# A change to a kernel

A Trainium2 kernel in Tile. Each change is traced through the code before it is run; then its result is given, and at the end why.

## The inputs

From the reference program:

~~~python
D_MODEL = 1024
BATCH = 1
SEQ = 256
DEPTH = 2
HEAD_DIM = 64
RET_DIM = D_MODEL // 4
RET_HEADS = RET_DIM // HEAD_DIM
RET_CHUNK = 128
SSD_DIM = D_MODEL // 2
SSD_HEADS = SSD_DIM // HEAD_DIM
SSD_GROUPS = 2
SSD_STATE = 64
SSD_CONV = 4
SSD_CHUNK = 128
SSD_CONV_DIM = SSD_DIM + 2 * SSD_GROUPS * SSD_STATE
SWA_DIM = D_MODEL // 4
SWA_HEADS = SWA_DIM // HEAD_DIM
SWA_KV_HEADS = 2
SWA_KV_DIM = SWA_KV_HEADS * HEAD_DIM
WINDOW = 128
REL_BUCKETS = 32
REL_MAX_DIST = WINDOW
MIX_DIM = RET_DIM + SSD_DIM + SWA_DIM
IN_SIZES = (RET_DIM, RET_DIM, RET_DIM, RET_DIM,
            SSD_DIM, SSD_CONV_DIM, SSD_HEADS,
            SWA_DIM, SWA_KV_DIM, SWA_KV_DIM)
IN_DIM = sum(IN_SIZES)
D_FF = 2816
N_EXPERTS = 8
TOP_K = 2
D_FF_EXPERT = 3584
N_DENSE = (DEPTH + 1) // 2
N_MOE = DEPTH // 2
DEEPNORM_ALPHA = (2 * DEPTH) ** 0.25
DEEPNORM_BETA = (8 * DEPTH) ** -0.25
LN_EPS = 1e-5
kernel_name = 'hybrid_ret_ssd_swa_moe_deepnorm_adaln'
~~~

The reference program's inputs, by name, type and shape:

~~~text
x: float32 [1, 256, 1024]
c: float32 [1, 1024]
positions: int32 [1, 256]
rel_bias: float32 [32, 4]
w_ada: float32 [2, 1024, 6144]
b_ada: float32 [2, 6144]
w_in: float32 [2, 1024, 2824]
w_out: float32 [2, 1024, 1024]
conv_w: float32 [2, 4, 768]
conv_b: float32 [2, 768]
dt_bias: float32 [2, 8]
a_log: float32 [2, 8]
d_skip: float32 [2, 8]
ssd_norm_w: float32 [2, 512]
sinks: float32 [2, 4]
ln_g: float32 [2, 2, 1024]
ln_b: float32 [2, 2, 1024]
ffn_w_gate: float32 [1, 1024, 2816]
ffn_w_up: float32 [1, 1024, 2816]
ffn_w_down: float32 [1, 2816, 1024]
router_w: float32 [1, 1024, 8]
router_b: float32 [1, 8]
expert_w_gate: float32 [1, 8, 1024, 3584]
expert_w_up: float32 [1, 8, 1024, 3584]
expert_w_down: float32 [1, 8, 3584, 1024]
~~~

## The kernel

This version passes the check below. Parts that the changes do not touch are left out, as marked.

~~~python
import itertools
import math
from collections import deque
from contextlib import ExitStack, contextmanager
import numpy as np
import concourse.bass as bass
import concourse.tile as tile
from concourse import mybir
from concourse._compat import with_exitstack
F32 = mybir.dt.float32
F32R = mybir.dt.float32r
I32 = mybir.dt.int32
# ... lines 13 to 16 left out
P = 128
D = 1024
NK = 8
T = 256
N_EXP = 8
FF_STEPS = 11
EX_STEPS = 7
ALPHA = 4.0 ** 0.25
EPS = 1e-5
NEG = -1e30
ORDERED = {mybir.EngineType.PE, mybir.EngineType.DVE, mybir.EngineType.Activation}
W_HALVES = 5
# ... lines 29 to 37 left out
N_BIG = 4
FIRST_AHEAD = False
ORDER = 28 * "BS"
SMALL = 64
PAIR_AT = (2, 4, 9, 25)
# ... lines 43 to 50 left out
    off, at = {}, 0
# ... lines 52 to 61 left out
def _constants():
# ... lines 63 to 65 left out
    parts["ident"] = np.eye(P, dtype=f)
# ... lines 67 to 79 left out
    own = np.where(i[None, :] <= i[:, None], 0.0, NEG).astype(f)
    prev = np.where(i[None, :] > i[:, None], 0.0, NEG).astype(f)
    parts["swamask"] = np.concatenate([prev, own], 1)
    parts["iota"] = np.broadcast_to(i.astype(f)[None], (P, P))
    parts["iota64"] = np.broadcast_to((i % 64).astype(f)[None], (P, P))
    parts["first"] = np.broadcast_to(np.where(np.arange(8) == 0, 1e6 if FIRST_AHEAD else 0.0, -np.arange(8.0)).astype(f)[None], (P, 8))
# ... lines 86 to 90 left out
    mixer = {k: parts.pop(k) for k in ("decayT", "dq", "swamask")}
# ... lines 92 to 127 left out
def _layout(a):
# ... lines 129 to 131 left out
    rows = []
    for l in range(2):
        rows += [a["b_ada"][l][2048:3072], a["b_ada"][l][5120:6144]]
        rows += [a["ln_g"][l, 0], a["ln_b"][l, 0], a["ln_g"][l, 1], a["ln_b"][l, 1]]
    out["rows"] = np.ascontiguousarray(np.stack(rows))
# ... lines 137 to 142 left out
    for l in range(2):
        w = a["w_in"][l]
        aq = w[:, C_AQ:C_AK].reshape(D, 2, 2, 64).transpose(0, 2, 1, 3).reshape(D, 256)
        cm.append(_kblocks(np.concatenate([w[:, C_XBC:C_DT], aq], 1), 4, 512))
        ak.append(_kblocks(w[:, C_AK:C_AV], 8, 128)[0, 0])
        tm.append(_kblocks(w[:, 0:1024], 4, 512))
        zw = np.concatenate([w[:, C_Z:C_XBC], w[:, C_DT:C_AQ], w[:, C_AV:]], 1)
        zz.append(_kblocks(zw, 4, 324))
# ... lines 151 to 156 left out
    ex = np.empty((N_EXP, EX_STEPS, 6, P, 2048), np.float32)
    for e in range(N_EXP):
        ex[e, :, 0:2] = _kblocks(a["expert_w_gate"][0, e], 4, 512)
        ex[e, :, 2:4] = _kblocks(a["expert_w_up"][0, e], 4, 512)
        ex[e, :, 4:6] = _kblocks(a["expert_w_down"][0, e], 2, 1024)[0].reshape(EX_STEPS, 2, P, 2048)
    out["wexp"] = ex.reshape(N_EXP * EX_STEPS * 6, P, 2048)
    return out, (coff, moff), poff
@with_exitstack
def block_stack_kernel(ctx: ExitStack, tc: tile.TileContext, I, out, coff, poff, cap=P):
    nc = tc.nc
    MULT, ADD, SUB, MAX = ALU.mult, ALU.add, ALU.subtract, ALU.max
    keep = ctx.enter_context(tc.tile_pool(name="keep", bufs=1))
    ring = ctx.enter_context(tc.tile_pool(name="ring", bufs=4))
    wpool = ctx.enter_context(tc.tile_pool(name="wsplit", bufs=W_HALVES))
    work = ctx.enter_context(tc.tile_pool(name="work", bufs=2))
# ... lines 172 to 174 left out
    psC = ctx.enter_context(tc.tile_pool(name="psC", bufs=1, space=bass.MemoryType.PSUM))
    def bankA():
        return psA.tile([P, 512], F32, tag="A", name="A")
    def bankB():
        return psB.tile([P, 512], F32, tag="B", name="B")
    def bankC():
        return psC.tile([P, 512], F32, tag="C", name="C")
# ... lines 182 to 186 left out
    mixc = work.tile([P, 2048], F32, tag="mixc", name="mixc", bufs=1)
# ... lines 188 to 196 left out
    ident, mle, mgt = C("ident"), C("mle"), C("mgt")
    crep = W("crep").rearrange("p (k m) -> p k m", k=NK)
    def slab(tag, name):
        return work.tile([P, 2048], F32, tag=tag, name=name, bufs=1)
    def tokens(tag, name):
        return slab(tag, name).rearrange("p (t d) -> p t d", t=2)
    x_tok = tokens("xa", "x_tok")
    xT = slab("xb", "xT").rearrange("p (k t) -> p k t", k=NK)
    raws = deque([lambda: ring.tile([P, 2048], F32, tag="raw", name="raw")] * 4)
    wpools = deque([wpool] * W_HALVES)
    last = {}
    def more_w(name, n=2):
        scope = tc.tile_pool(name=name, bufs=n)
        pool = scope.__enter__()
        wpools.extend([pool] * n)
        return pool, scope
    def less_w(pool, scope=None):
        while pool in wpools:
            wpools.remove(pool)
        if scope is not None:
            scope.__exit__(None, None, None)
    def raw_slot(pool):
        return lambda: pool.tile([P, 2048], F32, tag="raw", name="raw")
    def load(src, n=2048, pieces=1):
        raw = raws[0]()
        raws.rotate(-1)
        for i in range(pieces):
            s = slice(n // pieces * i, n // pieces * (i + 1))
            last["load"] = nc.sync.dma_start(out=raw[:, s], in_=src[:, s])
        return raw
    class Halves:
        def __init__(self, tiles, m):
            self.tiles, self.m = tiles, m
        def __getitem__(self, at):
            s = at[1]
            i = s.start // self.m
            return self.tiles[i][:, s.start - i * self.m:s.stop - i * self.m]
    def split(src, n=2048, cuts=1):
        return split_raw(load(src, n), n, cuts)
    def split_half(pool, raw, i, n=2048, cuts=1, eng=nc.vector):
        w = pool.tile([P, 2, 1024], F32R, tag="raw", name="w")
# ... lines 238 to 240 left out
        for at in range(0, h, m):
            s, r = slice(at, at + m), raw[:, h * i + at:h * i + at + m]
# ... lines 243 to 245 left out
    def split_raw(raw, n=2048, cuts=1):
        ws = []
        for i in range(2):
            ws.append(split_half(wpools[0], raw, i, n, cuts))
            wpools.rotate(-1)
        return [Halves(w, n // 2) for w in zip(*ws)]
    class Feed:
# ... lines 253 to 255 left out
        def fill(self, n):
            while True:
                if not self.half:
                    if not self.items or (kind := self.items[0][0]) == "r" and self.n["r"] >= BLOCKS_AHEAD \
                            or kind == "w" and self.n["w"] >= n:
                        return
                    src, pieces = self.items.popleft()[1:]
                    raw = load(src(), pieces=pieces)
                    if kind == "r":
                        self.ready.append((kind, raw))
                        self.n["r"] += 1
                    else:
                        self.half.extend([(raw, 0), (raw, 1)])
                elif self.n["w"] < n:
                    self.ready.append(("w", split_half(wpool, *self.half.popleft())))
                    self.n["w"] += 1
                else:
                    return
        def take(self):
            self.fill(W_HALVES)
# ... lines 276 to 278 left out
    def mm3(ps, a1, a2, b1, b2, start, stop, **kw):
        nc.tensor.matmul(ps, lhsT=a1, rhs=b1, start=start, stop=False, **kw)
        nc.tensor.matmul(ps, lhsT=a1, rhs=b2, start=False, stop=False, **kw)
        last["mm"] = nc.tensor.matmul(ps, lhsT=a2, rhs=b1, start=False, stop=stop, **kw)
    modc = [keep.tile([P, 48], F32, name=f"modc{l}") for l in range(2)]
    def ada_load(l, b):
        raw = ada_pool.tile([P, 2048], F32, tag="ada", name="ada")
        nc.sync.dma_start(out=raw, in_=I["wada"][l, b])
        return raw
    def ada_sum(l, b, bank):
        raw = ada_load(l, b).rearrange("p (k n) -> p k n", k=NK)
        part = ada_pool.tile([P, 256], F32, tag="part", name="part")
        nc.vector.tensor_scalar(part, raw[:, 0, :], crep[:, 0, 0:1], None, op0=MULT)
        for k in range(1, NK):
            nc.vector.scalar_tensor_tensor(part, raw[:, k, :], crep[:, k, 0:1], part, op0=MULT, op1=ADD)
        return bank(), part, C("one")
    def ada_part(l, b, bank, raw=None):
        raw = (ada_load(l, b) if raw is None else raw).rearrange("p (k n) -> p k n", k=NK)
        ps = bank()
        for r in range(2):
            for q in range(4):
                k = 4 * r + q
                nc.tensor.matmul(ps[32 * q:32 * q + 32, 0:256], lhsT=crep[:, k, :], rhs=raw[:, k, :],
                                 start=(r == 0), stop=(r == 1))
        part = ada_pool.tile([P, 256], F32, tag="part", name="part")
        nc.scalar.copy(part, ps[:, 0:256])
# ... lines 305 to 313 left out
    def ada_cols(l, b, on_dve=False):
        ada_emit(l, b, *(ada_sum if on_dve else ada_part)(l, b, bankC))
    def row_load(g, i):
        nc.sync.dma_start(out=g, in_=I["rows"][i:i + 1, :].to_broadcast([P, D]))
        return g
    def gate_tile(part_i):
        if part_i == 0:
            last["pair"] = tokens("pair", "ga")
            return last["pair"][:, 0, :]
        return work.tile([P, D], F32, tag="row", name="gf", bufs=1)
    def ada_rows(l, part_i):
        g = row_load(gate_tile(part_i), 6 * l + part_i)
        for j in range(4):
            ps, part, sel = ada_part(l, (8 if part_i == 0 else 20) + j, bankC)
            nc.tensor.matmul(ps[:, 256:512], lhsT=sel.to_broadcast([P, P]), rhs=part, start=True, stop=True)
            s = slice(256 * j, 256 * j + 256)
            nc.vector.scalar_tensor_tensor(g[:, s], ps[:, 256:512], 1.0, g[:, s], op0=ADD, op1=ADD)
        return g
    def row_products(cols, j, ps):
        for c in range(4):
            nc.tensor.matmul(ps[:, c * P:(c + 1) * P], lhsT=cols[:, 4 * j + c:4 * j + c + 1].to_broadcast([P, P]),
                             rhs=ident, start=True, stop=True)
    def row_evacuate(g, j, ps, scale=1.0):
        nc.scalar.activation(g[:, 512 * j:512 * j + 512], ps, AF.Copy, scale=scale)
    def row_half(g, cols, j, scale=1.0):
        ps = bankC()
        row_products(cols, j, ps)
        row_evacuate(g, j, ps, scale)
# ... lines 342 to 348 left out
    h1 = work.tile([P, NK, T], F32R, tag="h1", name="h1", bufs=1)
    h2 = work.tile([P, NK, T], F32R, tag="h2", name="h2", bufs=1)
    def make_ht(hp, t, R, ac):
        ts = slice(t * P, t * P + P)
        for k4, ht in enumerate(h_rows(hp, t, R, ac)):
            ks = slice(4 * k4, 4 * k4 + 4)
            ia = nc.scalar.copy(h1[:, ks, ts], ht)
            iv = nc.vector.tensor_tensor(h2[:, ks, ts], ht, h1[:, ks, ts].bitcast(F32), op=SUB)
        tail[:] = [ia, iv]
    def h_rows(hp, t, R, ac):
        hts = []
        for k4 in range(2):
            ps = bankB().rearrange("p (c n) -> p c n", c=4)
            for c in range(4):
                k = 4 * k4 + c
                nc.tensor.transpose(ps[:, c, :], R[:, t, k * P:(k + 1) * P], ident)
            ht = hp(k4) if callable(hp) else hp.tile([P, 4, P], F32, tag="h32", name="h32", bufs=4)
            for c in range(4):
                k = 4 * k4 + c
                sc, sh = ac[:, 0, k:k + 1], ac[:, 1, k:k + 1]
                if k4 == 0 or t == 0:
                    nc.scalar.activation(ht[:, c, :], ps[:, c, :], AF.Identity, scale=sc, bias=sh)
                else:
                    nc.vector.tensor_scalar(ht[:, c, :], ps[:, c, :], sc, sh, op0=MULT, op1=ADD)
            hts.append(ht)
# ... lines 374 to 376 left out
    def behind(*what):
        with ExitStack() as st:
            for ins in what or tail:
                st.enter_context(tc.issue_after(ins.ins))
            yield
    def make_h(hp, k, src, sc, sh):
        nc.scalar.activation(h1[:, k, :], src, AF.Identity, scale=sc, bias=sh)
        t = hp.tile([P, T], F32, tag="h32", name="h32", bufs=2)
        nc.vector.tensor_scalar(t, src, sc, sh, op0=MULT, op1=ADD)
# ... lines 386 to 410 left out
    def bias_table():
        scr = dram.tile([4, P, P], F32, name="relscr")
        ps = bankB().rearrange("p (h m) -> p h m", h=4)
# ... lines 414 to 416 left out
        rr = work.tile([P, 4, P], F32, tag="row", name="rr", bufs=1)
# ... lines 418 to 428 left out
    def norm_stats(t, acc, g, xold, R):
        st = work.tile([P, 2, 6], F32, tag="st", name="st")
        for j in range(2):
            s = slice(512 * j, 512 * j + 512)
            nc.vector.tensor_tensor(R[:, t, s], acc[j], g[:, s], op=MULT)
            nc.vector.scalar_tensor_tensor(R[:, t, s], xold[:, t, s], ALPHA, R[:, t, s], op0=MULT, op1=ADD)
            nc.vector.bn_stats(st[:, j, :], R[:, t, s])
        return row_scale(st)
    def row_scale(st):
        ag = work.tile([P, 2], F32, tag="ag", name="ag")
        nc.vector.bn_aggr(ag, st.rearrange("p a b -> p (a b)"))
        rs = work.tile([P, 3], F32, tag="rs", name="rs")
        nc.vector.tensor_scalar(rs[:, 1:2], ag[:, 1:2], EPS, None, op0=ADD)
        nc.vector.tensor_scalar(rs[:, 2:3], ag[:, 0:1], -1.0, None, op0=MULT)
        rsqrt(rs[:, 0:1], rs[:, 1:2])
        nc.gpsimd.tensor_tensor(rs[:, 1:2], rs[:, 2:3], rs[:, 0:1], op=MULT)
        return rs
# ... lines 446 to 449 left out
    def next_h(hp, g, xold, R, cols, ahead):
        def follow(t, acc):
            rs = norm_stats(t, acc, g, xold, R)
            if t == 0:
                norm_scale(0, R, rs)
            else:
                ac = cols()
# ... lines 457 to 465 left out
    def affine_rows(R, l, j):
        rows = tokens("pair", "gb")
# ... lines 468 to 470 left out
    def affine_cols(l, j, lm, base):
        ac = work.tile([P, 2, NK], F32, tag="ac", name="ac")
# ... lines 473 to 477 left out
    def tm_products(ps, w, kh, tiles, n, part=(0, 4), ends=(0, NK - 1)):
# ... lines 479 to 486 left out
    def cm_products(ps, w, kh, part=(0, 4)):
# ... lines 488 to 492 left out
    def mixers(l, fill, zw, quads):
        with tc.tile_pool(name=f"mix{l}", bufs=2) as mp:
            def t1(name, shape):
                return mp.tile(shape, F32, tag="t1", name=name, bufs=6)
            def t2(name, shape=None):
                return mp.tile(shape or [P, 512], F32, tag="t2", name=name, bufs=13)
            def t4(name, shape):
                return mp.tile(shape, F32, tag="t4", name=name, bufs=4)
# ... lines 501 to 536 left out
            def convolve(quad, pairs):
                for i in pairs:
                    ps = quad[i % 2]
                    v = t2("cv", [P, 2, T])
                    for c in range(2):
                        ch = 2 * i + c
                        nc.scalar.activation(v[:, c, :], ps[:, c, :], AF.Identity, scale=cw[:, ch, 3:4],
                                             bias=W(f"cb{l}")[:, ch:ch + 1])
# ... lines 545 to 650 left out
            def rotate():
# ... lines 652 to 655 left out
                for t in range(2):
                    src = ra[t].rearrange("p (h a d) -> p h a d", h=8, a=2)
# ... lines 658 to 727 left out
            def retain():
# ... lines 729 to 753 left out
                gs = mp.tile([P, 4, 8], F32, tag="gs", name="gs", bufs=1)
# ... lines 755 to 766 left out
            def attend():
                nonlocal yw
                pw = bankC()
                for t, lg, nb in ((0, lg0, 1), (1, lg1, 2)):
                    pt = t2("pT", [P, 4, P]) if t == 0 else t4("pT", [P, 8, P])
# ... lines 772 to 812 left out
            def small_mix(y, k0):
                yt = y.rearrange("p (t h) d -> p t (h d)", t=2)
# ... lines 815 to 831 left out
    def out_proj(l, between, norm):
        acc = [[bankA(), bankA()] for _ in range(2)]
# ... lines 834 to 856 left out
    def dense_ffn(pre, first, between, norm):
        acc = [[bankA(), bankA()] for _ in range(2)]
        with tc.tile_pool(name="ffn", bufs=2) as fp:
# ... lines 860 to 915 left out
    def route(hp, feed, late, R, ac, g, xold):
        def small(name, dt=F32):
            return work.tile([P, 2, 8], dt, tag=name, name=name, bufs=1)
        lg, mx, fx, s1, s2, S, gate = (small(n) for n in ("lg", "mx", "fx", "sa", "sb", "S", "gate"))
# ... lines 920 to 956 left out
        def follow(t, acc):
            rs = norm_stats(t, acc, g, xold, R)
# ... lines 959 to 962 left out
            xs.append(work.tile([P, 2, D], F32R, tag="h1", name="x1", bufs=1))
            xs.append(work.tile([P, 2, D], F32R, tag="h2", name="x2", bufs=1))
# ... lines 965 to 980 left out
        ps, total = cps
        nc.tensor.matmul(ps[:, 8:16], lhsT=mle, rhs=S[:, 1, :], start=False, stop=True)
        nc.tensor.matmul(total[:, 0:8], lhsT=ones, rhs=S[:, 1, :], start=False, stop=True)
        sv = work.tile([P, 2, 8], F32, tag="sv", name="sv", bufs=1)
        svf, Sf = sv.rearrange("p t e -> p (t e)"), S.rearrange("p t e -> p (t e)")
        nc.vector.tensor_tensor(svf, ps[:, 0:16], Sf, op=MULT)
        nc.vector.tensor_scalar(svf, svf, -1.0, None, op0=ADD)
        def square(name):
            return work.tile([P, 8, 8], F32, tag=name, name=name, bufs=1)
        def row(name, dt=F32):
            return work.tile([P, 8], dt, tag=name, name=name, bufs=1)
        key, rank, off, offi = row("key"), row("rank"), row("off"), row("offi", I32)
        above, at = square("above"), square("at")
        nc.vector.scalar_tensor_tensor(key, total[:, 0:8], 8.0, C("first"), op0=MULT, op1=ADD)
        nc.vector.tensor_tensor(above, key[:, None, :].to_broadcast([P, 8, 8]), key[:, :, None].to_broadcast([P, 8, 8]), op=ALU.is_gt)
        nc.vector.tensor_reduce(rank, above, axis=AX.X, op=ADD)
        nc.vector.tensor_tensor(at, iota[:, 0:8, None].to_broadcast([P, 8, 8]), rank[:, None, :].to_broadcast([P, 8, 8]), op=ALU.is_equal)
        nc.vector.tensor_tensor(above, at, iota[:, None, 0:8].to_broadcast([P, 8, 8]), op=MULT)
        nc.vector.tensor_reduce(off, above, axis=AX.X, op=ADD)
        nc.vector.tensor_scalar(offi, off, float(6 * EX_STEPS), None, op0=MULT)
        for t in range(2):
            gates(t)
        def by_rank(src, name):
            to = small(name)
            for t in range(2):
                nc.vector.tensor_tensor(above, at, src[:, t, None, :].to_broadcast([P, 8, 8]), op=MULT)
# ... lines 1007 to 1011 left out
        cmax = work.tile([P, 1], F32, tag="cmax", name="cmax", bufs=1)
        cint = work.tile([P, 1], I32, tag="cint", name="cint", bufs=1)
# ... lines 1014 to 1017 left out
        nc.vector.tensor_scalar(room, room, float(P), None, op0=ADD)
        return xs, sv, gate, cint, svr, gater, offi, room
    def plan():
        ops, n = [], {"B": 0, "S": 0}
        def at(kind, i):
            return (i // EX_STEPS + (N_BIG if kind == "S" else 0), i % EX_STEPS)
        for c in ORDER:
            i = n[c]
            n[c] += 1
            last = i == EX_STEPS * (N_BIG if c == "B" else N_EXP - N_BIG) - 1
            ops.append((c + "up", *at(c, i)))
            if c == "S" and last:
                ops.append(("Bturn", *at("B", n["B"] - 1)))
                ops.append(("Bdown", *at("B", n["B"] - 1)))
            if i:
                ops.append((c + "down", *at(c, i - 1)))
        return ops + [("Sdown", N_EXP - 1, EX_STEPS - 1)]
    where = {}
    def block(rank, i):
        if FIRST_AHEAD and rank == 0:
            return I["wexp"][i]
        if rank not in where:
            where[rank] = nc.values_load(where["offsets"][0:1, rank:rank + 1], engines=[mybir.EngineType.SP], min_val=0,
                                         max_val=(N_EXP - 1) * EX_STEPS * 6,
                                         skip_runtime_bounds_check_because="an expert's number, from a comparison of counts")
        return I["wexp"][bass.ds(where[rank] + i, 1)].rearrange("o p n -> (o p) n")
    def expert_blocks(ops):
        items = []
        for op, rank, b in ops:
            blocks = {"up": range(0, 4), "down": range(4, 6), "turn": ()}[op[1:]]
            items += [["r" if op[0] == "S" else "w", lambda rank=rank, i=6 * b + i: block(rank, i), 1] for i in blocks]
        items[-1][2] = 2
        return items
    def moe(mp, guests, own, feed, ops, xs, sv, gate, cint, svr, gater, offi, room, ac, acc, gf):
        x1, x2 = xs
        xr = dram.tile([T, D], F32, name="xr")
        for t in range(2):
            nc.gpsimd.dma_start(out=xr[t * P:(t + 1) * P, :], in_=acc[:, t, :])
        def one_hot(col, tag="pr", iota="iota"):
            pr = mp.tile([P, 2, P], F32R, tag=tag, name="pr", bufs=1)
# ... lines 1058 to 1060 left out
        def chosen(pr, k, n):
            ps = bankB()[:, 0:n]
            for t in range(2):
                for xs in (x1, x2):
                    nc.tensor.matmul(ps, lhsT=xs[:, t, k * P:(k + 1) * P], rhs=pr[:, t, 0:n],
                                     start=(t == 0 and xs is x1), stop=(t == 1 and xs is x2))
            return ps
        def affined(o, ps, k):
            if k >= 4:
                nc.scalar.activation(o, ps, AF.Identity, scale=ac[:, 0, k:k + 1], bias=ac[:, 1, k:k + 1])
            else:
                nc.vector.tensor_scalar(o, ps, ac[:, 0, k:k + 1], ac[:, 1, k:k + 1], op0=MULT, op1=ADD)
        def halves(ex):
            ex["he"] = [[mp.tile([P, 4, P], F32R, tag=f"he{i}", name=f"he{i}", bufs=2) for i in range(2)] for _ in range(2)]
        def gather(ex, k, t32, eng=nc.gpsimd):
# ... lines 1076 to 1078 left out
            nc.scalar.copy(a1, t32)
            eng.tensor_tensor(a2, t32, a1.bitcast(F32), op=SUB)
        def fetch(ex):
            ex["rows"] = mp.tile([P, D], F32, tag="srows" if ex["small"] else "brows", name="rows", bufs=1)
            nc.gpsimd.indirect_dma_start(ex["rows"], None, xr, bass.IndirectOffsetOnAxis(ap=ex["ix"], axis=0))
        def turn_rows(ex, k4):
            ps = bankB()
            for c in range(4):
                k = 4 * k4 + c
                nc.tensor.transpose(ps[:, c * P:(c + 1) * P], ex["rows"][:, k * P:(k + 1) * P], ident)
            later(0, turned_rows, ex, k4, ps)
        def turned_rows(ex, k4, ps):
            n = SMALL if ex["small"] else P
            if ex["small"]:
                t = mp.tile([P, 4, n], F32, tag="hs", name="hs", bufs=2)
                ex["he"].append(t)
            else:
                t = mp.tile([P, 4, n], F32, tag="t32", name="t32", bufs=1)
            for c in range(4):
                k = 4 * k4 + c
                nc.vector.tensor_scalar(t[:, c, :], ps[:, c * P:c * P + n], ac[:, 0, k:k + 1], ac[:, 1, k:k + 1], op0=MULT, op1=ADD)
            if not ex["small"]:
                a1, a2 = ex["he"][k4]
                nc.scalar.copy(a1, t)
                nc.vector.tensor_tensor(a2, t, a1.bitcast(F32), op=SUB)
        def slots(ex, gcol, ps):
            p32 = ex["pr"].bitcast(F32)
            for t in range(2):
                nc.tensor.transpose(ps[:, t * P:(t + 1) * P], p32[:, t, :], ident)
# ... lines 1108 to 1111 left out
        def slotted(ex, ps):
            small = ex["small"]
            if ex["r"]:
                ex["ix"] = mp.tile([P, 1], U32, tag="ixs" if small else "ix", name="ix", bufs=1)
                nc.vector.tensor_copy(ex["ix"], ps[:, 257:258])
                fetch(ex)
            pt = mp.tile([P, 2, P], F32 if small else F32R, tag="pts" if small else "pt", name="pt", bufs=2)
            nc.vector.tensor_copy(pt.rearrange("p t n -> p (t n)"), ps[:, 0:256])
            gs = mp.tile([P, 1], F32, tag="gss" if small else "gslot", name="gslot", bufs=2)
            nc.vector.tensor_copy(gs, ps[:, 256:257])
            ex["pt"], ex["gs"] = pt, gs
        due, jobs, held, yp = [], deque(), [], []
        def later(n, f, *args):
            due.append([n, f, args])
        def evacuate():
            if not held:
                return False
            f, ps = held.pop()
            f(ps)
            return True
        def tick(wide=True):
            ready = [d for d in due if d[0] == 0]
            due[:] = [[n - 1, f, args] for n, f, args in due if n > 0]
            for _, f, args in ready:
                f(*args)
            if not evacuate() and wide and jobs:
                products, after = jobs.popleft()
                ps = bankC()
                products(ps)
                held.append((after, ps))
        def up_part(take, he):
            ps = bankB()
            for q in range(4):
                w1, w2 = take()
                for kk in range(2):
                    k = 2 * q + kk
                    s = slice(512 * kk, 512 * kk + 512)
# ... lines 1149 to 1152 left out
        def act(box, ps):
            sg = mp.tile([P, 512], F32, tag="sg", name="sg", bufs=1)
# ... lines 1155 to 1158 left out
        def turn(box):
            ps = bankB()
            for c in range(4):
                nc.tensor.transpose(ps[:, c * P:(c + 1) * P], box["sg"][:, c * P:(c + 1) * P], ident)
            return ps
        def turned(box, ps):
            a1 = mp.tile([P, 512], F32R, tag="a1", name="a1", bufs=1)
            a2 = mp.tile([P, 512], F32R, tag="a2", name="a2", bufs=1)
            nc.scalar.copy(a1, ps)
            nc.vector.tensor_tensor(a2, ps, a1.bitcast(F32), op=SUB)
            box["a"] = [a.rearrange("p (c n) -> p c n", c=4) for a in (a1, a2)]
        def down(take, box, first, last):
            a, y = box["a"], box["ex"]["y"]
            for c in range(4):
                w = take()
                for j in range(2):
                    s = slice(512 * j, 512 * j + 512)
                    mm3(y[j], a[0][:, c, :], a[1][:, c, :], w[0][:, s], w[1][:, s], first and c == 0, last and c == 3)
                tick()
        def up_small(ex):
            box, ps = dict(ex=ex), bankB()
            for q in range(4):
                raw = feed.take()
                g, kh = q // 2, q % 2
                for kk in range(4):
                    k = 4 * kh + kk
                    for h in range(2):
                        nc.tensor.matmul(ps[64 * h:64 * h + 64, 256 * g:256 * g + 256], lhsT=ex["he"][k // 4][:, k % 4, :],
                                         rhs=raw[:, 512 * kk + 256 * h:512 * kk + 256 * h + 256], start=(k == 0), stop=(k == NK - 1))
                if q == 3:
                    later(0, act_small, box, ps)
                    later(0, gated_small, box, ps)
                tick(False)
            return box
        def act_small(box, ps):
            box["sg"] = mp.tile([P, 256], F32, tag="sgs", name="sgs", bufs=1)
            nc.scalar.activation(box["sg"], ps[:, 0:256], AF.Silu)
        def gated_small(box, ps):
            nc.vector.tensor_tensor(box["sg"], ps[:, 256:512], box["sg"], op=MULT)
            jobs.appendleft((lambda ps: turn_small(box, ps), lambda ps: turned_small(box, ps)))
        def turn_small(box, ps):
            for c in range(2):
                nc.tensor.transpose(ps[:, c * P:(c + 1) * P], box["sg"][:, c * P:(c + 1) * P], ident)
# ... lines 1202 to 1211 stand in the diff
                                         rhs=raw[:, 1024 * c + 512 * j:1024 * c + 512 * j + 512],
                                         start=(first and h == 0 and c == 0), stop=(last and h == 1 and c == 1))
                tick(False)
        def scaled(ex, j, step, eng=nc.vector):
            s = slice(512 * j, 512 * j + 512)
            if step == 0:
                yt = yp[0].tile([P, 512], F32, tag="yt", name="yt")
                nc.vector.scalar_tensor_tensor(yt, ex["y"][j], ex["gs"], gf[:, s], op0=MULT, op1=MULT)
                ex["y", j] = [yt]
            elif step == 1:
                y1 = yp[0].tile([P, 512], F32R, tag="y1", name="y1")
                nc.scalar.copy(y1, ex["y", j][0])
                ex["y", j].append(y1)
            else:
                yt, y1 = ex["y", j]
                y2 = yp[0].tile([P, 512], F32R, tag="y2", name="y2")
                eng.tensor_tensor(y2, yt, y1.bitcast(F32), op=SUB)
                ex["y", j] = y1, y2
        def scatter(ex, j, t, ps):
            ys = ex["y", j]
            for y in ys:
                nc.tensor.matmul(ps, lhsT=ex["pt"][:, t, :], rhs=y, start=(y is ys[0]), stop=(y is ys[-1]))
        def collect(j, t, ps):
            s = slice(512 * j, 512 * j + 512)
            nc.vector.tensor_tensor(acc[:, t, s], ps, acc[:, t, s], op=ADD)
        def output(ex, j, step=0):
            if step < 3:
                scaled(ex, j, step, nc.gpsimd)
                return later(2 if step == 2 else 0, output, ex, j, step + 1)
            def products(ps, t):
                scatter(ex, j, t, ps)
                if (j, t) == (0, 1):
                    later(0, output, ex, 1)
            for t in range(2):
                jobs.append((lambda ps, t=t: products(ps, t), lambda ps, t=t: collect(j, t, ps)))
        def scaled_small(ex):
            yt = yp[0].tile([P, 512], F32, tag="yts", name="yts")
            for j in range(2):
                r = slice(64 * j, 64 * j + 64)
                nc.vector.scalar_tensor_tensor(yt[r, :], ex["y"][r, :], ex["gs"][r, :], gf[r, 512 * j:512 * j + 512], op0=MULT, op1=MULT)
            ex["yt"] = yt
        def scatter_small(ex, j, t, ps):
            r = slice(64 * j, 64 * j + 64)
            nc.tensor.matmul(ps, lhsT=ex["pt"][r, t, :], rhs=ex["yt"][r, :], start=True, stop=True)
        def output_small(ex):
            scaled_small(ex)
            for j, t in itertools.product(range(2), range(2)):
                jobs.append((lambda ps, j=j, t=t: scatter_small(ex, j, t, ps), lambda ps, j=j, t=t: collect(j, t, ps)))
        def rank_col(src, r):
            return lambda t: src[:, t, r:r + 1]
        def start(r):
            small = r >= N_BIG
            s, g = (sv, gate) if FIRST_AHEAD and r == 0 else (svr, gater)
            ex = dict(r=r, small=small, he=[], pr=one_hot(rank_col(s, r), *(("prs", "iota64") if small else ())))
            jobs.append((lambda ps: slots(ex, rank_col(g, r), ps), lambda ps: slotted(ex, ps)))
            return ex
        def gathers(ex):
            if not ex["small"]:
                halves(ex)
            for k4 in range(2):
                later(1 + k4, turn_rows, ex, k4)
        def rows_job(rows, i, j):
            cols = W(("lng10", "lnb10")[i])
            def after(ps):
                row_evacuate(rows[:, i, :], j, ps, ALPHA)
                if (i, j) == (1, 1):
                    affine(acc, rows)
            jobs.append((lambda ps: row_products(cols, j, ps), after))
        def experts():
            banks = [bankA() for _ in range(4)]
            ex = {0: start(0)}
            halves(ex[0])
            t32 = mp.tile([P, 4, P], F32, tag="t32", name="t32", bufs=1)
            for k in range(NK):
                gather(ex[0], k, t32, nc.vector if k >= 4 else nc.gpsimd)
            raws.extend([lambda: slab("h1", "raw"), lambda: slab("h2", "raw")])
            looked, wanted = [N_BIG], [N_BIG]
            boxes = {}
            for op, r, b in ops[:-1]:
                i = r * EX_STEPS + b
                box = boxes.get((r, b))
                if op == "Bup":
                    if i == PAIR_AT[0] or i == PAIR_AT[3]:
                        raws.remove(guests[0])
                    if i == PAIR_AT[1]:
                        rows = tokens("pair", "gb")
                        for a, j in itertools.product(range(2), range(2)):
# ... lines 1299 to 1304 stand in the diff
                        yp.append(own())
                    if looked:
                        e = looked.pop()
                        ex[e] = start(e)
                    if b == HOT_AT and r + 1 < N_BIG:
                        ex[r + 1] = start(r + 1)
                    box = boxes[r, b] = dict(ex=ex[r])
                    ps = up_part(feed.take, ex[r]["he"])
                    if i:
# ... lines 1314 to 1328 stand in the diff
                    later(0, turned, box, turn(box))
                    while due:
                        tick()
                elif op == "Bdown":
                    if b == 0:
                        ex[r]["y"] = [banks[2 * r % 3], banks[(2 * r + 1) % 3]]
                    down(feed.take, box, b == 0, b == EX_STEPS - 1)
                    if b == EX_STEPS - 1 and r < N_BIG - 1:
                        later(SCALE_AT, output, ex[r], 0)
                elif op == "Sup":
                    boxes[r, b] = up_small(ex[r])
                    if r + 1 < N_EXP and b in (HOT_AT, EX_STEPS - 1):
                        (looked if b == HOT_AT else wanted).append(r + 1)
                elif op == "Sdown":
                    if b == 0:
                        ex[r]["y"] = banks[3]
                    down_small(box, b == 0, b == EX_STEPS - 1)
                    if b == EX_STEPS - 1:
                        later(0, output_small, ex[r])
# ... lines 1348 to 1374 stand in the diff
                gc = mp.tile([P, 2, 1], F32, tag="gc", name="gc", bufs=1)
                nc.vector.tensor_copy(full, room[:, bass.ds(e, 1)])
                nc.vector.tensor_copy(sc, sv[:, :, bass.ds(e, 1)])
                nc.vector.tensor_scalar(sc, sc, full, None, op0=SUB)
                nc.vector.tensor_copy(gc, gate[:, :, bass.ds(e, 1)])
                ex = dict(r=1, small=False, pr=one_hot(lambda t: sc[:, t, :]), y=[bankA(), bankA()])
                ps = bankC()
                slots(ex, lambda t: gc[:, t, :], ps)
                slotted(ex, ps)
                gathers(ex)
                while due:
                    tick()
                for b in range(EX_STEPS):
                    def block(i):
                        return lambda: I["wexp"][bass.ds(e * (6 * EX_STEPS) + (6 * b + i), 1)].rearrange("o p n -> (o p) n")
                    over, box = Feed(("w", block(i), 1) for i in range(6)), dict(ex=ex)
                    act(box, up_part(over.take, ex["he"]))
                    gated(box, up_part(over.take, ex["he"]))
                    turned(box, turn(box))
                    down(over.take, box, b == 0, b == EX_STEPS - 1)
                for j in range(2):
                    for step in range(3):
                        scaled(ex, j, step)
                    for t in range(2):
# ... lines 1399 to 1407 stand in the diff
    zb, quads = [], {}
    def first_products():
        order = ["a0", "a4", "a1", "a5", "x0", "z0", "a2", "q2", "a6", "q0", "a3", "a7", "x1", "z1", "q3", "q1", "cst"]
        free = {"a": 2, "w": 4}
        raws, ws, parts = {}, {}, {}
        banks = itertools.cycle((bankB, bankC))
        def fetch():
            while order:
                kind, j = order[0][0], int(order[0][1]) if len(order[0]) == 2 else 0
                room = "a" if order[0] in ("a0", "a4", "a2", "a6", "a7") else "w"
                if kind in "azq":
                    if free[room] == 0:
                        return
                    free[room] -= 1
                name = order.pop(0)
                if room == "a":
                    raws[name] = ada_load(0, j)
                elif kind == "a":
                    raws[name] = load(I["wada"][0, j])
                elif kind == "z":
                    raws[name] = load(I["wz"][0, 1, j], 4 * 324)
                elif kind == "q":
                    raws[name] = load(I["wcm"][0, j // 2, j % 2])
# ... lines 1431 to 1437 left out
        def part(b):
            parts[b] = ada_part(0, b, next(banks), raws.pop(f"a{b}"))
            free["a" if b in (0, 4, 2, 6, 7) else "w"] += 1
            fetch()
        def emit(b):
            ada_emit(0, b, *parts.pop(b))
# ... lines 1444 to 1446 left out
        def halve(name):
            ws[name] = split_raw(raws.pop(name), 4 * 324 if name[0] == "z" else 2048, FIRST_CUTS)
            free["w"] += 1
# ... lines 1450 to 1457 left out
        zb.extend((bankB(), bankB()))
# ... lines 1459 to 1466 left out
    with tc.tile_pool(name="tables", bufs=1) as sp:
        with tc.manual_schedule(engines=ORDERED | {mybir.EngineType.SP}):
# ... lines 1469 to 1471 left out
    for l in range(2):
        g_box = {}
        def fill(part, l=l):
            if part == "fill_h":
                with behind(last["load"]):
                    for b in (12, 16, 13, 17, 14, 18, 15, 19):
                        ada_cols(l, b)
            elif part == "tables":
                with behind(last["load"], last["mm"]):
                    bias_table()
            elif part == "x_tok":
                with behind(last["load"]):
                    nc.sync.dma_start(out=x_tok.rearrange("p t d -> p (t d)"), in_=I["xtok"])
            else:
                i = 0 if part == "fill_a" else 1
                with behind(last["load"]):
                    g_box["af"[i]] = ada_rows(l, i) if l == 0 else gate_row(l, i)
        mixers(l, fill, zw, quads if l == 0 else None)
        if l == 0:
            wx = more_w("wx0")
        Rn = tokens("xb", "R")
        ac = affine_cols(l, 0, l, 24)
        xold = R
        if l == 0:
            first = bankB()
# ... lines 1497 to 1500 left out
            def ahead_z():
                box.append([bankA(), bankA()])
                tm_products(box[0], ws[0], 0, (0,), 324)
            pre, ws, box = [], [], []
            with tc.manual_schedule(engines=ORDERED):
                out_proj(0, split_ffn, next_h(wx[0], g_box["a"], xold, Rn, lambda: ac, lambda: up_products(first, 0, 0, pre[0])))
            R = Rn
            affine_rows(R, 0, 0)
            gf = g_box["f"]
            Rn2 = tokens("xa", "R")
            dense_ffn(pre, first, split_z, next_h(wx[0], gf, R, Rn2, lambda: affine_cols(0, 1, 1, 0), ahead_z))
# ... lines 1512 to 1515 left out
            R = Rn2
# ... lines 1517 to 1520 left out
        else:
            def hp(k4, spare=last["pair"][:, 1, :]):
                return spare[:, 512 * k4:512 * k4 + 512].rearrange("p (c n) -> p c n", c=4)
            with tc.tile_pool(name="ring2", bufs=RING2) as ring2, tc.tile_pool(name="moe", bufs=2) as mp, ExitStack() as owns:
                lent = tc.tile_pool(name="lent", bufs=1)
                lent_pool = lent.__enter__()
                guests = [lambda: slab("pair", "raw"), raw_slot(lent_pool)]
                def own():
                    lent.__exit__(None, None, None)
                    return owns.enter_context(tc.tile_pool(name="own", bufs=1))
                late = [raw_slot(ring2)] * RING2 + [lambda: slab("mixc", "raw"), lambda: slab("xa", "raw")]
                with tc.manual_schedule(engines=ORDERED):
                    ops = plan()
                    feed = Feed(expert_blocks(ops))
                    routed = route(hp, feed, late, Rn, ac, g_box["a"], xold)
                    where["offsets"] = routed[6]
                less_w(wx[0])
                less_w(wy[0])
                i = raws.index(late[-1])
                for pool, n in ((wy[0], 6 - W_HALVES), (wx[0], 2)):
                    for _ in range(n):
# ... lines 1542 to 1566 stand in the diff
    import concourse.bacc as bacc
    from concourse.bass_utils import run_bass_kernel_spmd
    a = {k: np.asarray(v) for k, v in inputs.items()}
    arrays, coff, poff = _layout(a)
    nc = bacc.Bacc("TRN2", target_bir_lowering=False, num_devices=1)
    I = {}
    send = {}
    for k, v in arrays.items():
        v = np.ascontiguousarray(v)
        send[f"in_{k}"] = v
        I[k] = nc.dram_tensor(f"in_{k}", v.shape, mybir.dt.from_np(v.dtype), kind="ExternalInput").ap()
    out = nc.dram_tensor("out_0", (T, D), F32, kind="ExternalOutput").ap()
    with tile.TileContext(nc) as tc:
# ... lines 1580 to 1582 left out
~~~

## The check

Each version is built for the chip and then run in the instruction-level simulator with its race detector on. The run must end, and the outputs must be finite and agree with the reference within bounds. A version can fail by a data race, a semaphore race, a deadlock, NaN or inf, wrong values, a read of memory that it has not written, or a refusal by the build. The simulator fills memory that was never written with NaN and refuses most reads of bytes that still belong to an earlier tile. Tile gives a tile its slot at its first write; tiles of one tag take their slots in the order in which the code first writes them, while other ready work may be reordered; a deadlock over slots is found when the kernel is built.

## Change 1, to the kernel above

~~~diff
--- before.py
+++ after.py
@@ -1202,10 +1202,12 @@
         def turned_small(box, ps):
             box["a"] = mp.tile([P, 2, P], F32, tag="as", name="as", bufs=1)
             nc.vector.tensor_copy(box["a"].rearrange("p c n -> p (c n)"), ps[:, 0:256])
-        def down_small(box, first, last):
+        def down_small(box, first, last, between=None):
             y = box["ex"]["y"]
             for h in range(2):
                 raw = feed.take()
+                if h == 1 and between is not None:
+                    between()
                 for c in range(2):
                     for j in range(2):
                         nc.tensor.matmul(y[64 * j:64 * j + 64, :], lhsT=box["a"][:, c, 64 * h:64 * h + 64],
@@ -1299,6 +1301,8 @@
                             rows_job(rows, a, j)
                     if i == PAIR_AT[2]:
                         raws.append(guests[0])
+                    if i == PAIR_AT[3] + 2:
+                        last_rows.append(tokens("pair", "gb"))
                     if i == OWN_AT[0]:
                         raws.remove(guests[1])
                     if i == OWN_AT[1]:
@@ -1314,15 +1318,13 @@
                         prior = boxes[(i - 1) // EX_STEPS, (i - 1) % EX_STEPS]
                         later(0, turned, prior, turn(prior))
                     later(0, act, box, ps)
-                    if wanted and not i and ORDER[1] == "S":
+                    if wanted and (i or ORDER[1] == "S"):
                         gathers(ex[wanted.pop()])
                     ps = up_part(feed.take, ex[r]["he"])
                     if i:
                         later(0, gated, box, ps)
                     else:
                         gated(box, ps)
-                    if i and wanted:
-                        gathers(ex[wanted.pop()])
                     if b == EX_STEPS - 1 and r + 1 < N_BIG:
                         gathers(ex[r + 1])
                 elif op == "Bturn":
@@ -1348,27 +1350,52 @@
             while due or jobs or held:
                 tick()
             big, small = ex[N_BIG - 1], ex[N_EXP - 1]
+            free = raws[0]()
+            gf2 = free[:, 0:512]
             for j in range(2):
-                for step in range(3):
-                    scaled(big, j, step)
-                for t in range(2):
-                    ps = (bankB, bankC)[t]()
-                    scatter(big, j, t, ps)
-                    collect(j, t, ps)
-            down_small(boxes[N_EXP - 1, EX_STEPS - 1], False, True)
-            scaled_small(small)
-            for j, t in itertools.product(range(2), range(2)):
-                ps = (bankB, bankC, bankB, bankB)[2 * j + t]()
-                scatter_small(small, j, t, ps)
-                collect(j, t, ps)
-                stat(t, j)
-        st = [work.tile([P, 2, 6], F32, tag="st", name="st") for _ in range(2)]
-        def stat(t, j):
-            nc.vector.bn_stats(st[t][:, j, :], acc[:, t, 512 * j:512 * j + 512])
+                r = slice(64 * j, 64 * j + 64)
+                nc.scalar.copy(gf2[r, :], gf[r, 512 * j:512 * j + 512])
+            for j in range(2):
+                yt = free[:, 512 + 512 * j:1024 + 512 * j]
+                nc.vector.scalar_tensor_tensor(yt, big["y"][j], big["gs"], gf[:, 512 * j:512 * j + 512], op0=MULT, op1=MULT)
+                big["y", j] = [yt]
+            def ahead():
+                for t, j in itertools.product(range(2), range(2)):
+                    ps = done[t, j] = (bankC if (t, j) == (1, 1) else bankB)()
+                    nc.tensor.matmul(ps, lhsT=ident, rhs=acc[:, t, 512 * j:512 * j + 512], start=True, stop=False)
+                    nc.tensor.matmul(ps, lhsT=big["pt"][:, t, :].bitcast(F32), rhs=big["y", j][0], start=False, stop=False)
+            feed.fill(W_HALVES)
+            for i in range(2):
+                row_load(last_rows[0][:, i, :], 10 + i)
+            down_small(boxes[N_EXP - 1, EX_STEPS - 1], False, True, ahead)
+            yt = free[:, 1536:2048]
+            nc.vector.scalar_tensor_tensor(yt, small["y"], small["gs"], gf2, op0=MULT, op1=MULT)
+            for t, j in itertools.product(range(2), range(2)):
+                r = slice(64 * j, 64 * j + 64)
+                nc.tensor.matmul(done[t, j], lhsT=small["pt"][r, t, :], rhs=yt[r, :], start=False, stop=True)
+            finish(lambda t, j: done[t, j])
+        done, free_rows = {}, []
+        def finish(of):
+            if not free_rows:
+                free_rows.append(raws[1]().rearrange("p (t d) -> p t d", t=2))
+            o, rs = free_rows[0], []
+            for t in range(2):
+                st = work.tile([P, 2, 6], F32, tag="st", name="st")
+                for j in range(2):
+                    nc.vector.bn_stats(st[:, j, :], of(t, j))
+                rs.append(row_scale(st))
+            for t, j in itertools.product(range(2), range(2)):
+                s = slice(512 * j, 512 * j + 512)
+                nc.vector.scalar_tensor_tensor(o[:, t, s], of(t, j), rs[t][:, 2:3], last_rows[0][:, 0, s], op0=ADD, op1=MULT)
+                nc.vector.scalar_tensor_tensor(o[:, t, s], o[:, t, s], rs[t][:, 0:1], last_rows[0][:, 1, s], op0=MULT, op1=ADD)
+                nc.sync.dma_start(out=out[t * P:(t + 1) * P, s], in_=o[:, t, s])
+        last_rows = []
         with tc.manual_schedule(engines=ORDERED | {mybir.EngineType.SP}):
             experts()
         cnt = nc.values_load(cint[0:1, 0:1], min_val=0, max_val=T, skip_runtime_bounds_check_because="a count of tokens")
         with tc.If(cnt > cap):
+            for t, j in itertools.product(range(2), range(2)):
+                nc.vector.tensor_copy(acc[:, t, 512 * j:512 * j + 512], done[t, j])
             with tc.For_i(0, N_EXP, 1) as e:
                 sc = mp.tile([P, 2, 1], F32, tag="sc", name="sc", bufs=1)
                 full = mp.tile([P, 1], F32, tag="full", name="full", bufs=1)
@@ -1399,9 +1426,7 @@
                         ps = bankC()
                         scatter(ex, j, t, ps)
                         collect(j, t, ps)
-            for t, j in itertools.product(range(2), range(2)):
-                stat(t, j)
-        return st
+            finish(lambda t, j: acc[:, t, 512 * j:512 * j + 512])
     wy = more_w("wy", 6 - W_HALVES)
     ada_scope = tc.tile_pool(name="ada", bufs=2)
     ada_pool = ada_scope.__enter__()
@@ -1542,25 +1567,7 @@
                         raws.insert(i, raw_slot(pool))
                 for slot in reversed(guests):
                     raws.insert(raws.index(late[-1]) + 1, slot)
-                st = moe(mp, guests, own, feed, ops, *routed, ac, Rn, g_box["f"])
-            rows = tokens("pair", "gb")
-            for i in range(2):
-                row_load(rows[:, i, :], 6 * l + 4 + i)
-            with tc.manual_schedule(engines=ORDERED | {mybir.EngineType.SP}):
-                rs = [row_scale(st[t]) for t in range(2)]
-                for t, j in ((0, 1), (0, 0), (1, 0), (1, 1)):
-                    s = slice(512 * j, 512 * j + 512)
-                    r = Rn[:, t, s]
-                    if (t, j) == (0, 1):
-                        nc.scalar.activation(r, r, AF.Identity, scale=rs[t][:, 0:1], bias=rs[t][:, 1:2])
-                        nc.gpsimd.tensor_tensor(r, r, rows[:, 0, s], op=MULT)
-                        nc.gpsimd.tensor_tensor(r, r, rows[:, 1, s], op=ADD)
-                    else:
-                        nc.vector.scalar_tensor_tensor(r, r, rs[t][:, 2:3], rows[:, 0, s], op0=ADD, op1=MULT)
-                        nc.vector.scalar_tensor_tensor(r, r, rs[t][:, 0:1], rows[:, 1, s], op0=MULT, op1=ADD)
-                for t, j in ((0, 0), (1, 0), (0, 1), (1, 1)):
-                    s = slice(512 * j, 512 * j + 512)
-                    nc.sync.dma_start(out=out[t * P:(t + 1) * P, s], in_=Rn[:, t, s])
+                moe(mp, guests, own, feed, ops, *routed, ac, Rn, g_box["f"])
     less_w(*wx)
     less_w(*wy)
 def kernel(**inputs):
~~~

### Trace

1. The hunks, in order.
- `down_small` gains `between`, called at h == 1 after the second `feed.take()`.
- At i == PAIR_AT[3] + 2 == 27, a tile object of tag "pair" (bufs=1) goes into `last_rows`.
- `gathers(ex[wanted.pop()])` moves from after the second `up_part` to before it. Its `turn_rows` use bankB.
- The tail of `experts`: `free = raws[0]()`, `gf2`, the `yt` slices, four PSUM tiles `done[t, j]` (three bankB, one bankC), two `row_load`s, and `finish` with `o = raws[1]()`.
- The `If` body copies `done` into `acc` and ends in `finish` on `acc`.
- The old normalisation and output DMAs after `moe` are removed.

2. Tag "pair". `raws.remove(guests[0])` runs at i = 2 and i = 25, and `raws.append(guests[0])` at i = 9, so the guest leaves the ring before i = 27. `tokens` at i = 27 writes nothing. The slot is taken at `row_load(last_rows[0][:, i, :], 10 + i)`, after every guest tile has been written. Is `gf` in the same tag? `gate_tile(1)` gives it tag "row", so no. Rows 10 and 11 are 6·1+4 and 6·1+5, which `_layout` fills with `ln_g[1, 1]` and `ln_b[1, 1]`. Closed.

3. Moved `gathers`. With ORDER = "BS"×28, `wanted` receives r+1 at Sup b = 6.
- Bup i = 0: pops rank 4, as before.
- Bup i = 7: pops rank 5. Its `start` ran at the Bup after b == HOT_AT. The value of HOT_AT is left out.
- `later(1 + k4, turn_rows, ...)` fires after q = 1 and q = 2 of the second `up_part`. Live B tiles at that point are the second `ps` plus one or two turn tiles. Each turn tile is read one tick later by `turned_rows`, which needs nothing from the open group.
- Tag "hs" has bufs=2. The last readers of the previous small expert's `he` are in Sup b = 6, issued before this Bup. No cycle.
- `ex["rows"]` is set in `slotted`, and the distance to it depends on HOT_AT, which is unseen.

4. Is `free` a slot that the last loads need? `raws[0]()` does not rotate. The last op, ("Sdown", 7, 6), has blocks 4 and 5 of kind "r". If either were still unloaded at that point, `feed.fill(W_HALVES)` would call `load`, and `raws[0]()` would ask the same source for a second tile while `free` is live until after `down_small`. With a one-slot slab that would be a cycle. BLOCKS_AHEAD and the body of `take` are left out. The printed `take` begins with `self.fill(W_HALVES)`, which loads ahead. If both blocks are already loaded, they sit in the last two ring positions, and `raws[0]` and `raws[1]` are the oldest entries, whose readers were issued earlier. The printed lines show no collision.

5. Bytes of `free` [128, 2048].
- 0:512 is `gf2`. Partitions 0–63 come from `gf[0:64, 0:512]` and 64–127 from `gf[64:128, 512:1024]`, so all 128 partitions are written before the read.
- 512:1024 and 1024:1536 are the big `yt` slices, and 1536:2048 is the small `yt`. The ranges are disjoint.
- `small["y"]` is `banks[3]`, where partitions 64j..64j+63 hold output half j. `gf2` matches that layout, and `small["gs"]` covers 128 partitions. One PSUM tensor input per VectorE instruction.
- `big["y"]` for r = 3 is `banks[0], banks[1]`, complete at the last Bdown, before `ops[-1]`.

6. PSUM slots in `ahead`. Three B tiles and one C tile stay live through `finish` and into the `If`. psC has bufs=1, and `while due or jobs or held` has emptied C. In `down_small`, `tick(False)` starts no job. The psB count is left out. The Bup code asks for three B tiles around one point: the first `ps`, `turn(prior)` and the second `ps`. The choice of three B plus one C, with psA holding four live banks, totals 4 + 3 + 1 = 8, the bank count. With psB at 2 the third tile would wait on `finish`, which needs all four. The total of 8 is consistent with 3.

7. Accumulation flags. The Trainium skill, PSUM — Partial Sum Buffer, states that a starting matmul clears the bits of its own bank only, and that later matmuls add where the bit is set.
- Each `done` tile has its own bank. The identity matmul has `start=True` and writes 128 × 512, setting all bits.
- `down_small` h = 1 writes only `banks[3]` with `start` false.
- `acc` is final, since the drain completed every `collect`.
- The sum is acc + big scatter + small scatter, the same terms as before.

8. Operands. `big["pt"]` is F32R and is read through `.bitcast(F32)` against an F32 `yt`, so both operands are F32, and the one-hot values are exact. The last matmul into each bank uses K = 64 at partitions 64j, after full-array matmuls into the same bank. That skill page warns of collisions between different row tiles of one tiling mode in one bank. Here j = 0 and j = 1 target different banks, and each bank gets one tiled write. That write also waits for the VectorE `yt`, which depends on `down_small` matmuls issued after `ahead`. The Trainium skill, TensorE: Matmul & The Clock Gate, states that matmuls finish in program order, so the earlier writes are complete.

9. `finish`. `bn_stats` reads 512 fp32 from PSUM on VectorE, with `st` in two slots for t = 0 and 1. `rs` has two slots, both live, and both are used. GpSimd in `row_scale` touches only SBUF. The formula (x − mean)·g·rstd + b uses `rs[:, 2:3]` and `rs[:, 0:1]`, as in the removed lines. Each [128, 512] quarter of `o` is written and then stored.

10. The `If`. `done` is read at the top of the body, then the loop asks for `bankC()` and `bankB()`. The C slot belongs to `done[1, 1]`, allocated outside, whose last reader lies inside the block. Its release must be usable within the same block, or the `bankC()` in the loop has no slot. Where the builder places that release is left open here. By program order the copy precedes the request, so the printed lines hold no cycle. The second `finish` reuses `o` and rewrites `out`. Both are the same tile and tensor, and Tile tracks them. New `st` and `rs` tiles replace finished ones.

11. Removed block. Its waits were on `rows`, `st` and `Rn`, and each has a counterpart in `finish`. No name from it is used later.

12. Weighing. No fault follows from the printed lines. Possible faults, ranked: a slot deadlock at build from `done` living into the `If` (step 10), then `free` meeting an unloaded block (step 4). The riskiest new access is the read of `done[1, 1]` in the `If`, closed by the `tensor_copy` into `acc` standing before the loop's first `bankC()`. The forecast is a pass, with a build deadlock as the main alternative.

Verdict before the run: it passes the check (chance of passing: 62 in 100).

### Result

The version deadlocked.

~~~text
DeadlockException: Deadlock detected!
Tile C_11494 (needed by I-11470, BassTileLoopBlock from kernel.py::1399) is waiting for a slot of tag 'C' (without tag= or offset=, a tile's tag is its name) of pool 'psC' (bufs=1); all of that tag's slots are held by C_11412.
If the tiles on a line above must be live at the same time, raise bufs= for their tag or give some of them another tag.
  line 1586, in kernel: with tile.TileContext(nc) as tc:
~~~

## Trying a fix

The message says that the `For_i` block, line 1399, needs C_11494 while C_11412 holds the only slot of psC. Before that loop the one C tile still in use is `done[1, 1]`. The change put its last reader, the `tensor_copy` into `acc`, inside `tc.If`. That body is scheduled as one unit, and the message shows the outside tile still held at the loop; step 10 counted on its release there. The three B tiles of `done` are likewise read there. The repair here is to end all reads of `done` before the `If`; copying first serves B and C alike. The same slip stands in `free_rows`: `o` lives across the loop, whose loads rotate through its source `raws[1]`, a likely cycle if that is a one-slot slab. Each `finish` should take its own tile.

~~~diff
--- before.py
+++ after.py
@@ -1375,9 +1375,7 @@
                 nc.tensor.matmul(done[t, j], lhsT=small["pt"][r, t, :], rhs=yt[r, :], start=False, stop=True)
             finish(lambda t, j: done[t, j])
-        done, free_rows = {}, []
+        done = {}
         def finish(of):
-            if not free_rows:
-                free_rows.append(raws[1]().rearrange("p (t d) -> p t d", t=2))
-            o, rs = free_rows[0], []
+            o, rs = raws[1]().rearrange("p (t d) -> p t d", t=2), []
             for t in range(2):
                 st = work.tile([P, 2, 6], F32, tag="st", name="st")
@@ -1393,8 +1391,8 @@
         with tc.manual_schedule(engines=ORDERED | {mybir.EngineType.SP}):
             experts()
+            for t, j in itertools.product(range(2), range(2)):
+                nc.vector.tensor_copy(acc[:, t, 512 * j:512 * j + 512], done[t, j])
         cnt = nc.values_load(cint[0:1, 0:1], min_val=0, max_val=T, skip_runtime_bounds_check_because="a count of tokens")
         with tc.If(cnt > cap):
-            for t, j in itertools.product(range(2), range(2)):
-                nc.vector.tensor_copy(acc[:, t, 512 * j:512 * j + 512], done[t, j])
             with tc.For_i(0, N_EXP, 1) as e:
                 sc = mp.tile([P, 2, 1], F32, tag="sc", name="sc", bufs=1)
~~~

All accesses to `done` now precede the `If`, so its three B slots and one C slot are free for the loop. The first `o` ends with its stores, and the second takes a slot after the loop. The copies follow the identity matmuls that read `acc`. Remaining risks are the left-out entries of `raws` and a fault in the new tail, such as a race or wrong values, that the build deadlock hid. A pass is likelier than not. Chance of passing: 77 in 100.

The patched version passed the check.

The pass confirms that ending the reads of `done` before the `If` cures the fault for the check; the patched version was not run on a chip. The four copies into `acc` now run unconditionally, and it is their place before the `If`, not merely before the loop, that frees the slots: change 1 already had them before the loop. The `free_rows` edit was not tested alone, and its reason, a one-slot slab at `raws[1]`, is a guess at left-out lines.

## Why change 1 failed

The rule is read from the message: a tile first written outside a `tc.If` and read inside it still holds its slot when a loop in that block asks for the tag, although the last read is written before the loop. In the earlier passing kernel the last outer C tile had its last read, in `collect`, inside `experts()`, so the loop's `bankC()` found the slot free.

On a chip. The build stops while the instructions are being ordered, so no program exists and nothing reaches a chip.

The trace in hindsight. Step 10 found the tile and the request, then closed on "By program order the copy precedes the request, so the printed lines hold no cycle." It had just left the place of the release open, and still assumed that the release follows the last read within the block. Step 12 repeated this when it called the read of `done[1, 1]` closed by the copy standing before the loop's first `bankC()`, although it ranked a slot deadlock from `done` first among the possible faults. It was an open risk, not a closed one.

Step 10 also examined only the C slot, although the three B tiles of `done` were read inside the same block while the loop asks for `bankB()`. It let `o` stay live over the loop as "the same tile and tensor" without asking whose slot the loop's loads would need; whether that would have failed was not run.

Step 4's suspicion, `free` meeting an unloaded block, did not come true: the patched version keeps `free = raws[0]()` without a rotation and passes. The counts i = 27 and rows 10 and 11 hold. Step 6's "four live banks" in `psA` is one too many at that point: `big["y"]` and `small["y"]` keep `banks[0]`, `banks[1]` and `banks[3]`, while `banks[2]` was last used for r = 2. As a sum of slots, 4 + 3 + 1 = 8 is right, but the `bufs` of `psA` and `psB` are not printed.

To carry over. When a tile first written outside a `tc.If` is still read inside that block, count the tile as holding its slot while a loop inside the block allocates, and compare that tile plus the loop's tiles of the same tag with `bufs`. Program order within the block does not close the check.
